# A change to a kernel

A Trainium2 kernel in raw Bass for eight cores. Each change is traced through the code before it is run; then its result is given, and at the end why.

## The inputs

From the reference program:

~~~python
D_MODEL = 1024
BATCH = 1
SEQ = 1024
DEPTH = 1
CHUNK = 64
WINDOW = 128
WIN_CHUNKS = WINDOW // CHUNK
HEAD_DIM = 64
N_Q_HEADS = 8
N_KV_HEADS = 2
Q_PER_KV = N_Q_HEADS // N_KV_HEADS
ATTN_WIDTH = N_Q_HEADS * HEAD_DIM
KV_WIDTH = N_KV_HEADS * HEAD_DIM
ROPE_THETA = 10000.0
CONV_WIDTH = D_MODEL // 2
CONV_K = 3
D_FF = 2816
FFN_RES = 0.5
ALPHA = (2.0 * DEPTH) ** 0.25
BETA = (8.0 * DEPTH) ** -0.25
LN_EPS = 1e-5
N_COND = 9
MAX_OFFSET = 1 << 14
SPLIT_Q = ATTN_WIDTH
SPLIT_K = SPLIT_Q + KV_WIDTH
SPLIT_V = SPLIT_K + KV_WIDTH
SPLIT_CB = SPLIT_V + CONV_WIDTH
SPLIT_CC = SPLIT_CB + CONV_WIDTH
SPLIT_CX = SPLIT_CC + CONV_WIDTH
SPLIT_GA = SPLIT_CX + D_MODEL
IN_WIDTH = SPLIT_GA + D_MODEL
kernel_name = "hybrid_swa_shortconv_macaron_encoder"
~~~

The reference program's inputs, by name, type and shape, before any split over the cores:

~~~text
x: float32 [1, 1024, 1024]
c: float32 [1, 1024]
positions: int32 [1, 1024]
w_cond: float32 [1, 1024, 9216]
b_cond: float32 [1, 9216]
ffn1_w1: float32 [1, 1024, 2816]
ffn1_w3: float32 [1, 1024, 2816]
ffn1_w2: float32 [1, 2816, 1024]
ln1_g: float32 [1, 1024]
ln1_b: float32 [1, 1024]
w_in: float32 [1, 1024, 4352]
attn_sinks: float32 [1, 8]
conv_w: float32 [1, 3, 512]
w_branch_attn: float32 [1, 512, 1024]
w_branch_conv: float32 [1, 512, 1024]
w_out: float32 [1, 1024, 1024]
ln2_g: float32 [1, 1024]
ln2_b: float32 [1, 1024]
ffn2_w1: float32 [1, 1024, 2816]
ffn2_w3: float32 [1, 1024, 2816]
ffn2_w2: float32 [1, 2816, 1024]
ln3_g: float32 [1, 1024]
ln3_b: float32 [1, 1024]
~~~

## The kernel

This version passes the check below. Parts that the changes do not touch are left out, as marked.

~~~python
from contextlib import ExitStack
import concourse.bass as bass
from concourse import mybir
import numpy as np
F32 = mybir.dt.float32
F32R = mybir.dt.float32r
I32 = mybir.dt.int32
ALU = mybir.AluOpType
ACT = mybir.ActivationFunctionType
AX = mybir.AxisListType
P = 128
CORES = 8
D = 1024
# ... lines 14 to 16 left out
HALO = CHUNK
KEYS = HALO + TOK
BAND = 2 * CHUNK
KD = D // P
# ... lines 21 to 24 left out
GROUP = Q_HEADS // KV_HEADS
# ... lines 26 to 37 left out
UNIT = 2048
NB = 512
RAW_SLOTS = 9
# ... lines 41 to 68 left out
MIX_PARTS = [("q", 2), ("gate_b", 2), ("kv", 1), ("gate_c", 2), ("conv_x", 2), ("ma0", 2),
             ("ma1", 2), ("mc0", 2), ("mc1", 2), ("a0", 1), ("c0", 1), ("a1", 1), ("c1", 1),
             ("out", 4)]
MIX = {}
for name_, n_ in MIX_PARTS:
    MIX[name_] = list(range(at_, at_ + n_))
# ... lines 75 to 81 left out
TAIL_PIECES = [(0, 0, 256), (0, 256, 512), (1, 0, 512), (0, 512, 768), (0, 768, 1024),
# ... lines 83 to 85 left out
SPLIT_NO = {w: i for i, w in enumerate(SPLIT)}
# ... lines 87 to 93 left out
START = [("cond", 0), ("cond", 1), ("weight", 0), ("weight", 1), ("cond", 2), ("cond", 3),
         ("weight", 2), ("weight", 3), ("cond", 4), ("cond", 5), ("weight", 4), ("weight", 5),
         ("cond", 6), ("weight", 6), ("weight", 7), ("cond", 7)]
def stream_order():
    order, c = list(START), KD
    after = {}
# ... lines 100 to 102 left out
    for part, n in (("gate_c", 0), ("gate_c", 1), ("conv_x", 0), ("conv_x", 1), ("ma0", 0),
                    ("ma0", 1), ("ma1", 0), ("mc0", 0), ("mc1", 0), ("a1", 0)):
        after[MIX[part][n]] = 1
    after[UP2[1][1]], after[UP2[3][1]], after[DOWN2[4][0]] = 1, 1, 2
    for w in range(N_START, N_WEIGHTS):
        order.append(("weight", w))
        for _ in range(after.get(w, 0)):
            order.append(("cond", c))
            c += 1
    assert c == N_COND_UNITS
    return order
# ... lines 114 to 120 stand in the diff
T_SINK = T_CONV + CONV_K * CONV_TILES
T_INV = T_SINK + Q_HEADS
T_EPS = T_INV + ROPE_HALF
T_HASHALO = T_EPS + 1
T_MASK = T_HASHALO + 1
T_EYE = T_MASK + 1
T_ALL = T_EYE + P
# ... lines 128 to 130 left out
CW3 = float(np.float32(TWO_PI - CW1 - CW2))
ROUND = float(1.5 * 2.0 ** 23)
PI_BELOW = float(np.nextafter(np.float32(np.pi), np.float32(0)))
Y = 4
YH = 6
Y_PARTS = [[(0, 512, Y), (512, 1024, Y + 1)], [(0, 512, Y), (512, 768, Y + 1), (768, 1024, 7)]]
GATE_BANK = [[0, 4] + [0] * (N_CHUNKS - 2), [2] * N_CHUNKS]
# ... lines 138 to 144 stand in the diff
               + [(k, 0, part) for k in range(4, 7) for part in range(2)]
               + [(k, 1, part) for part in range(2) for k in range(4, 7)]
               + [(7, j, part) for j in range(2) for part in range(2)],
# ... lines 148 to 153 stand in the diff
            return ctx.enter_context(nc.semaphore(name))
        at = [nc.sbuf_base + (-nc.sbuf_base) % 32]
        def place(name, shape, dt=F32, offset=None):
            size = 4 * int(np.prod(shape[1:]))
            size += (-size) % 32
            if offset is None:
                offset = at[0]
# ... lines 161 to 163 left out
        raw, _ = place("raw", [P, RAW_SLOTS, UNIT])
        w_hi, _ = place("w_hi", [P, SPLIT_SLOTS, UNIT], F32R)
        w_lo, _ = place("w_lo", [P, RAW_SLOTS, UNIT], F32R, nc.sbuf_base + (-nc.sbuf_base) % 32)
        h_a, _ = place("h_a", [P, KD, 2 * P], F32R)
        h_b, _ = place("h_b", [P, KD, P], F32R)
        h_full, _ = place("h_full", [P, KD, KEYS])
        silu_c, _ = place("silu_c", [P, D])
        xm, _ = place("xm", [P, D])
        pre, _ = place("pre", [P, D])
        ln_rows, _ = place("ln_rows", [P, N_ROWS, D])
        grow, _ = place("grow", [P, D])
        tab, _ = place("tab", [P, T_ALL])
        pos_i, _ = place("pos_i", [P, 2], I32)
        pos_f, _ = place("pos_f", [P, 2])
        mod, _ = place("mod", [P, N_COND, KD])
        base, _ = place("base", [P, 2, KD])
        coef0, _ = place("coef0", [P, 2, KD])
        coef, _ = place("coef", [P, 2, 2, KD])
        gcol, _ = place("gcol", [P, KD])
        gate_col, _ = place("gate_col", [P, 3, KD])
        stats, _ = place("stats", [P, 2, 6 * len(Y_PARTS[1])])
        mv, _ = place("mv", [P, 2, 2])
        std, _ = place("std", [P, 2, 1])
        rstd, _ = place("rstd", [P, 2, 1])
        ang, _ = place("ang", [P, 2, ROPE_HALF])
        turn, _ = place("turn", [P, 2, ROPE_HALF])
        turns, _ = place("turns", [P, 2, ROPE_HALF])
        cos_t, _ = place("cos_t", [P, 2, ROPE_HALF])
        sin_t, _ = place("sin_t", [P, 2, ROPE_HALF])
        nsin_t, _ = place("nsin_t", [P, 2, ROPE_HALF])
        soft, _ = place("soft", [P, 6, Q_HEADS])
        warm, _ = place("warm", [P, 1])
        ones, _ = place("ones", [P, P])
# ... lines 197 to 206 left out
        hi_start, _ = place("hi_start", [P, SPLIT_SLOTS, UNIT], F32R, ffn_end)
# ... lines 208 to 245 left out
        sig_c, _ = place("sig_c", [P, D], F32, t2_at)
        mg_a, _ = place("mg_a", [P, KD, P], F32R, gc_at)
        mg_b, _ = place("mg_b", [P, KD, P], F32R, gch_at)
        mg, _ = place("mg", [P, D], F32, late)
        g_t, o = place("g_t", [P, 2 * len(TAIL), P], F32, ffn_end)
        assert end <= nc.sbuf_usable_end, (end, nc.sbuf_usable_end)
        ps = ctx.enter_context(nc.psum_tensor("ps", [P, 8, NB], F32))
# ... lines 253 to 257 left out
        eye = tab[:, T_EYE:T_EYE + P]
        eye_h = tab[0:HALO, T_EYE:T_EYE + HALO]
        has_halo = tab[:, T_HASHALO:T_HASHALO + 1]
        c_one = grow[0:1, :]
        xh_first = pre[0:HALO, :]
        raw_in = [sem(f"raw_in{i}") for i in range(RAW_SLOTS)]
        tab_in, c_in = sem("tab_in"), sem("c_in")
        xm_in, xh_in, pos_in = sem("xm_in"), sem("xh_in"), sem("pos_in")
        ones_made, c_spread, x_turned, xt_read, xh_kept = (
            sem("ones_made"), sem("c_spread"), sem("x_turned"), sem("xt_read"), sem("xh_kept"))
        tail_in = [sem(f"tail_in{i}") for i in range(len(TAIL_PIECES))]
        stored = sem("stored")
        hi_done, lo_done, cond_done, unit_mm = (sem("hi_done"), sem("lo_done"), sem("cond_done"),
                                                sem("unit_mm"))
        silu_c_done = sem("silu_c_done")
        rows_mm, rows_read = sem("rows_mm"), sem("rows_read")
        coef_done, h_made, h_hi, h_ready = sem("coef_done"), sem("h_made"), sem("h_hi"), sem("h_ready")
        silu_done, gate_moved, gate_sum, silu_h_done, up_moved = (
            sem("silu_done"), sem("gate_moved"), sem("gate_sum"), sem("silu_h_done"), sem("up_moved"))
        g_done, gh_done, g_turned, g_hi, g_ready = (sem("g_done"), sem("gh_done"), sem("g_turned"),
                                                    sem("g_hi"), sem("g_ready"))
        gate_made, grow_mm, grow_ready = sem("gate_made"), sem("grow_mm"), sem("grow_ready")
        y_half, y_moved, var_done, std_done, xn_done, xn_turned = (
            sem("y_half"), sem("y_moved"), sem("var_done"), sem("std_done"), sem("xn_done"),
            sem("xn_turned"))
        varh_done, stdh_done, xnh_done, xnh_turned = (sem("varh_done"), sem("stdh_done"),
                                                      sem("xnh_done"), sem("xnh_turned"))
        hh_made, hh_ready = sem("hh_made"), sem("hh_ready")
        angles_done, trig_done = sem("angles_done"), sem("trig_done")
        q_roped, k_roped, kh_roped, v_read, kv_moved, v_halo = (
            sem("q_roped"), sem("k_roped"), sem("kh_roped"), sem("v_read"), sem("kv_moved"),
            sem("v_halo"))
        qk_turned, qk_read, scores_mm, max_done, exp_done, sums_done, prob_done = (
            sem("qk_turned"), sem("qk_read"), sem("scores_mm"), sem("max_done"),
            sem("exp_done"), sem("sums_done"), sem("prob_done"))
        prob_turned, probt_read, av_mm, at_hi, at_ready = (
            sem("prob_turned"), sem("probt_read"), sem("av_mm"), sem("at_hi"), sem("at_ready"))
        gc_read, gc_moved, cx_moved, u_done, uh_done, gb_read = (
            sem("gc_read"), sem("gc_moved"), sem("cx_moved"), sem("u_done"), sem("uh_done"),
            sem("gb_read"))
        u_turned, ut_read, tap_done, conv_done, cv_hi, cv_ready = (
            sem("u_turned"), sem("ut_read"), sem("tap_done"), sem("conv_done"), sem("cv_hi"),
# ... lines 300 to 306 stand in the diff
        def _(sp):
            def slot_free(s):
                if s >= RAW_SLOTS:
                    kind, n = STREAM[s - RAW_SLOTS]
                    if kind == "weight":
                        sp.wait_ge(unit_mm, n + 1)
                    else:
# ... lines 314 to 318 left out
            sp.dma_start(tab[:, :], table).then_inc(tab_in, 16)
            for s in range(len(STREAM) - len(TAIL)):
                load_unit(s)
                if s == 0:
                    sp.dma_start(xm[:, :], x_main).then_inc(xm_in, 16)
                    sp.dma_start(xh_first, x_halo).then_inc(xh_in, 16)
                if s == len(START):
                    sp.dma_start(pos_i[:, :], pos).then_inc(pos_in, 16)
            def tail_columns(t, lo, hi):
                return t.rearrange("p (t d) -> p t d", d=D)[:, :, lo:hi]
            for w in TAIL:
                slot_free(PLACE[("weight", w)])
            for piece, (i, lo, hi) in enumerate(TAIL_PIECES):
                s = PLACE[("weight", TAIL[i])]
                sp.dma_start(tail_columns(raw[:, s % RAW_SLOTS, :], lo, hi),
                             tail_columns(stream[s], lo, hi)).then_inc(tail_in[piece], 16)
            for n in range(2):
                cols = slice(n * NB, (n + 1) * NB)
                sp.wait_ge(y_ready, n + 1)
                sp.dma_start(out[:, cols], xm[:, cols]).then_inc(stored, 16)
            sp.wait_ge(stored, 32)
        @block.tensor
        def _(pe):
            def products(dst, a, b, hi, lo, first, last):
                pe.matmul(dst, a, hi, start=first, stop=False)
                pe.matmul(dst, b, hi, start=False, stop=False)
                return pe.matmul(dst, a, lo, start=False, stop=last)
            def halo_products(dst, a, hi, lo, first, last):
                pe.matmul(dst, a, hi, start=first, stop=False)
                return pe.matmul(dst, a, lo, start=False, stop=last)
            def split_parts(w, cols):
                return (hi_tile(w)[:, cols],
                        w_lo[:, PLACE[("weight", w)] % RAW_SLOTS, cols])
            def plain_tile(w, kk, bank, k):
                s = PLACE[("weight", w)]
                slot = s % RAW_SLOTS
                if kk == 0:
                    pe.wait_ge(raw_in[slot], 16 * (s // RAW_SLOTS + 1))
                mm = pe.matmul(ps[:, bank, :], h_full[:, k, 0:P],
                               raw[:, slot, kk * NB:(kk + 1) * NB], start=(k == 0),
                               stop=(k == KD - 1))
                if kk == UNIT // NB - 1:
                    mm.then_inc(unit_mm, 1)
            def unit_tile(units, i, kk, bank, width, a, b, halo):
# ... lines 363 to 367 left out
                hi, lo = split_parts(w, slice(kk * width, (kk + 1) * width))
                mm = products(ps[:, bank, 0:width], a[:, k, 0:P], b[:, k, :], hi, lo, first, last)
                if halo is not None:
                    mm = halo_products(ps[:, halo, 0:width], a[:, k, P:2 * P], hi, lo, first, last)
                if kk == depth - 1:
                    mm.then_inc(unit_mm, 1)
# ... lines 374 to 393 left out
            def turn_g(f, j):
# ... lines 395 to 397 left out
                for t in range(FF_CHUNKS[j] // P):
                    cols = slice(t * P, (t + 1) * P)
                    mm = pe.transpose(ps[:, TURN_BANK[f][j], cols], g[:, cols], eye)
                if f == 0:
                    for t in range(FF_CHUNKS[j] // P):
                        mm = pe.transpose(ps[:, TURN_BANK[f][j] + 1, t * HALO:(t + 1) * HALO],
                                          g_h[:, t * P:(t + 1) * P], eye_h)
                mm.then_inc(g_turned, 1)
            def down_unit(f, j, i, own=True, halo=True):
# ... lines 407 to 410 left out
                for n, (c0, c1, bank) in enumerate(Y_PARTS[f]):
                    for t in range(2):
                        tile = 2 * i + t
                        hi, lo = split_parts(w, slice(t * D + c0, t * D + c1))
                        first, last = j == 0 and tile == 0, final and t == 1
                        if own:
                            mm = products(ps[:, bank, 0:c1 - c0], g_a[:, j % 2, tile, 0:P],
                                          g_b[:, j % 2, tile, :], hi, lo, first, last)
                        if halo and f == 0:
                            mm = halo_products(ps[:, YH + n, :], g_a[:, j % 2, tile, P:2 * P],
                                               hi, lo, first, last)
                    if final and own:
                        mm.then_inc(y_half, 1)
                if f == 1 or halo:
                    mm.then_inc(unit_mm, 1)
            def tail_piece(piece):
                i, lo, hi = TAIL_PIECES[piece]
                s = PLACE[("weight", TAIL[i])]
                c0, bank = next((c0, bank) for c0, c1, bank in Y_PARTS[1] if c0 <= lo < c1)
                pe.wait_ge(g_ready, 2 * N_CHUNKS - 1 + i)
                pe.wait_ge(tail_in[piece], 16)
                for t in range(2):
                    mm = pe.matmul(ps[:, bank, lo - c0:hi - c0], g_t[:, 2 * i + t, :],
                                   raw[:, s % RAW_SLOTS, t * D + lo:t * D + hi],
                                   start=False, stop=(i == 1 and t == 1))
                return mm
# ... lines 437 to 445 left out
            def row(bank, col):
                for k in range(KD):
                    mm = pe.transpose(ps[:, bank + k // 4, (k % 4) * P:(k % 4 + 1) * P],
                                      col[:, k:k + 1].broadcast_to([P, P]), eye)
                return mm
            def gate_row(i):
                pe.wait_ge(gate_made, i + 1)
                row(GROW_BANK[i], gate_col[:, i, :]).then_inc(grow_mm, 1)
            def gate_half_row(n):
                pe.wait_ge(gate_made, 3 + n)
                for k in range(4):
                    mm = pe.transpose(ps[:, GROW_BANK[2] + n, k * P:(k + 1) * P],
# ... lines 458 to 463 stand in the diff
                def halo(bank):
                    return bank + 1 if f == 0 else None
                for k, j, part in FIRST_TILES[f]:
                    i, kk = divmod(k, UNIT // NB)
                    units, bank = ((gate[j], GATE_BANK[f][j]), (up[j], UP_BANK[f][j]))[part]
                    ready(k)
                    if units[i] in PLAIN:
                        plain_tile(units[i], kk, bank, k)
                    else:
                        unit_tile(units, i, kk, bank, NB, h_a, h_b, halo(bank))
                for j in range(first, N_CHUNKS):
# ... lines 475 to 480 left out
                    bank = GATE_BANK[f][j]
                    project(gate[j], bank, FF_CHUNKS[j], halo=halo(bank),
# ... lines 483 to 488 left out
                    bank = UP_BANK[f][j]
                    project(up[j], bank, FF_CHUNKS[j], halo=halo(bank))
# ... lines 491 to 502 left out
                            down_unit(f, i, 1)
                        turn_g(f, j)
                last = N_CHUNKS - 1
                down_unit(f, last - 1, 0, halo=False)
                turn_g(f, last)
                if f == 1:
                    last_downs()
# ... lines 510 to 515 stand in the diff
            def turn_norm(i):
                pe.wait_ge(xn_done, i + 1)
                for k in range(KD):
                    mm = pe.transpose(ps[:, k // 4, (k % 4) * P:(k % 4 + 1) * P],
# ... lines 520 to 527 stand in the diff
                mm = pe.matmul(ps[:, C_BANK + n, :], ones[0:1, :], c_one[:, n * NB:(n + 1) * NB],
# ... lines 529 to 536 stand in the diff
                                  xm[:, k * P:(k + 1) * P], eye)
            mm.then_inc(x_turned, 1)
            pe.wait_ge(silu_c_done, 1)
            pe.wait_ge(xh_in, 16)
            for k in range(KD):
# ... lines 542 to 556 stand in the diff
            for k in range(KD):
                mm = pe.transpose(ps[:, 2, k * HALO:(k + 1) * HALO], pre_h[:, k * P:(k + 1) * P],
                                  eye_h)
            mm.then_inc(xnh_turned, 1)
            project_plain(MIX["gate_b"], 0)
            pe.wait_ge(h_ready, KD + KD // 2)
            pe.wait_ge(hh_ready, 1)
            project(MIX["kv"], 4, 2 * P, halo=6)
# ... lines 565 to 568 left out
            for j in range(GROUP):
                pe.transpose(ps[:, 1, j * P:(j + 1) * P], q_r[:, j * P:(j + 1) * P], eye)
            pe.transpose(ps[:, 2, 0:P], k_r[:, :], eye)
            pe.transpose(ps[:, 2, P:P + HALO], k_rh[:, :], eye_h).then_inc(qk_turned, 1)
            pe.wait_ge(gb_read, 1)
            for kk in range(UNIT // NB):
                unit_tile(MIX["conv_x"], 0, kk, 3, NB, h_a, h_b, 0)
# ... lines 576 to 578 left out
            for j in range(GROUP):
                for grp in range(KV_HEADS):
                    dims = slice(grp * HEAD_DIM, (grp + 1) * HEAD_DIM)
                    for n in range(TOK // CHUNK):
                        tokens, band = (slice(n * CHUNK, n * CHUNK + CHUNK),
                                        slice(n * CHUNK, n * CHUNK + BAND))
                        mm = pe.matmul(ps[tokens, SCORE_BANK[grp], j * BAND:(j + 1) * BAND],
                                       q_t[dims, j, tokens], k_t[dims, band], start=True, stop=True)
            mm.then_inc(scores_mm, 1)
            for kk in range(UNIT // NB):
                unit_tile(MIX["conv_x"], 1, kk, 3, NB, h_a, h_b, 0)
# ... lines 590 to 592 left out
            for i in range(CONV_TILES):
                pe.transpose(ps[:, 3, i * P:(i + 1) * P], u[:, i * P:(i + 1) * P], eye)
            for i in range(CONV_TILES):
                pe.transpose(ps[:, 0, i * HALO:(i + 1) * HALO], u_h[:, i * P:(i + 1) * P], eye_h)
            for i in range(CONV_TILES):
                mm = pe.transpose(ps[:, 2, i * P:(i + 1) * P], gate_b[:, i * P:(i + 1) * P], eye)
            mm.then_inc(u_turned, 1)
# ... lines 600 to 602 left out
            for h in range(Q_HEADS):
                mm = pe.transpose(ps[:, 5 + h // GROUP, (h % GROUP) * P:(h % GROUP + 1) * P],
                                  prob[:, h, :], eye)
            mm.then_inc(prob_turned, 1)
# ... lines 607 to 609 left out
            for n, values in enumerate((v_band, v_m)):
                tokens = slice(n * CHUNK, (n + 1) * CHUNK)
                for grp in range(KV_HEADS):
                    dims = slice(grp * HEAD_DIM, (grp + 1) * HEAD_DIM)
                    heads = slice(grp * GROUP, (grp + 1) * GROUP)
                    mm = pe.matmul(ps[dims, 3, :].rearrange("p (h t) -> p h t", h=GROUP)
                                   [:, :, tokens], values[:, dims], prob_t[:, heads, tokens],
                                   start=True, stop=True)
            mm.then_inc(av_mm, 1)
# ... lines 619 to 624 left out
            project(MIX["c0"], 1, NB, cv_a, cv_b)
            project(MIX["a1"], 2, NB, at_a, at_b)
            def turn_merged(n, bank):
                pe.wait_ge(mg_done, n + 1)
                for i in range(4):
                    k = 4 * n + i
                    mm = pe.transpose(ps[:, bank, i * P:(i + 1) * P], mg[:, k * P:(k + 1) * P], eye)
                mm.then_inc(mg_turned, 1)
            def out_unit(i):
                kh, n = divmod(i, 2)
# ... lines 635 to 644 stand in the diff
            project(MIX["c1"], 3, NB, cv_a, cv_b)
# ... lines 646 to 655 stand in the diff
        @block.scalar
        def _(act):
            split = 0
            def highs(upto):
                nonlocal split
                while split < len(SPLIT) and SPLIT[split] < upto:
                    s = PLACE[("weight", SPLIT[split])]
                    act.wait_ge(raw_in[s % RAW_SLOTS], 16 * (s // RAW_SLOTS + 1))
                    if split >= N_START:
                        before = split - (SPLIT_SLOTS if split >= N_START + SPLIT_SLOTS else N_START)
                        act.wait_ge(unit_mm, SPLIT[before] + 1)
# ... lines 667 to 671 left out
            def read_g(f, j):
# ... lines 673 to 681 left out
                hi = copy(g_a[:, j % 2, 0:n, 0:P],
                          ps[:, b, 0:n * P].rearrange("p (t c) -> p t c", c=P))
                if f == 0:
                    hi = copy(g_a[:, j % 2, 0:n, P:P + HALO],
                              ps[:, b + 1, 0:n * HALO].rearrange("p (t c) -> p t c", c=HALO))
                hi.then_inc(g_hi, 1)
            def silu_gate(f, j):
                done, n, b = f * N_CHUNKS + j, FF_CHUNKS[j], GATE_BANK[f][j]
                act.wait_ge(unit_mm, FFN[f][0][j][-1] + 1)
# ... lines 691 to 697 left out
            def silu_halo(j):
# ... lines 699 to 703 left out
                act.wait_ge(unit_mm, UP1[j][-1] + 1)
# ... lines 705 to 749 left out
            def root(i, rows, var, done, std_sem):
                act.wait_ge(var, done)
                act.activation(std[rows, i, :], mv[rows, i, 1:2], ACT.Sqrt, bias=tab[rows, T_EPS:T_EPS + 1])\
                    .then_inc(std_sem, 1)
            def load_root_table():
                act.activation(warm[:, :], tab[:, T_EPS:T_EPS + 1], ACT.Sqrt)
# ... lines 756 to 763 left out
            act.activation(silu_c[:, :].rearrange("p (b n) -> p b n", b=2),
                           ps[:, C_BANK:C_BANK + 2, :], ACT.Silu).then_inc(silu_c_done, 1)
            def read_row(r):
                act.wait_ge(rows_mm, r + 1)
                b = ROW_BANK[r]
                copy(ln_rows[:, r, :].rearrange("p (b n) -> p b n", b=2), ps[:, b:b + 2, :])\
                    .then_inc(rows_read, 1)
            def first_input(k):
                act.wait_ge(coef_done, k + 1)
                act.activation(h_full[:, k, :], h_full[:, k, :], ACT.Identity,
                               bias=coef0[:, 0, k:k + 1], scale=coef0[:, 1, k:k + 1])\
# ... lines 775 to 782 stand in the diff
                     ps[:, X_BANK + n, :].rearrange("p (k t) -> p k t", k=4)).then_inc(xt_read, 1)
            act.wait_ge(x_turned, 2)
# ... lines 785 to 798 stand in the diff
                .then_inc(y_moved, 1)
            modulate(0)
            root(1, slice(0, HALO), varh_done, 1, stdh_done)
            act.wait_ge(xnh_turned, 1)
            for k in range(KD):
                act.activation(h_full[:, k, P:KEYS], ps[:, 2, k * HALO:(k + 1) * HALO], ACT.Identity,
                               bias=coef[:, 0, 1, k:k + 1], scale=coef[:, 0, 0, k:k + 1])\
                    .then_inc(hh_made, 1)
            highs(MIX["gate_c"][0] + 1)
            act.wait_ge(unit_mm, MIX["gate_b"][-1] + 1)
            copy(gate_b[:, :], ps[:, 0, :]).then_inc(gb_read, 1)
            highs(MIX["kv"][-1] + 1 + AHEAD)
            act.wait_ge(unit_mm, MIX["kv"][-1] + 1)
# ... lines 812 to 816 left out
            act.wait_ge(unit_mm, MIX["gate_c"][-1] + 1)
# ... lines 818 to 824 left out
            act.wait_ge(unit_mm, MIX["conv_x"][-1] + 1)
# ... lines 826 to 837 left out
            for i in range(CONV_TILES):
                tap = act.activation(c_t[:, i, :], u_t[:, i, 0:TOK], ACT.Copy,
                                     scale=tab[:, T_CONV + i:T_CONV + i + 1])
# ... lines 841 to 846 left out
            def sigmoid(dst, n, part, bank):
                act.wait_ge(unit_mm, MIX[part][-1] + 1)
                act.activation(dst[:, n * NB:(n + 1) * NB], ps[:, bank, :], ACT.Sigmoid)\
# ... lines 850 to 858 left out
            highs(MIX["c0"][-1] + 1)
# ... lines 860 to 864 left out
            highs(MIX["c1"][-1] + 1)
            sigmoid(sig_c, 1, "mc1", 4)
            load_root_table()
            read_gate_row(1)
            def read_merged(n, bank):
                act.wait_ge(mg_turned, n + 1)
                copy(mg_a[:, 4 * n:4 * n + 4, :], ps[:, bank, :].rearrange("p (i t) -> p i t", i=4))\
                    .then_inc(mg_hi, 1)
# ... lines 873 to 881 stand in the diff
            root(0, slice(0, P), var_done, 3, std_done)
        @block.gpsimd
        def _(pool):
            pool.memset(ones[0:1, :], 1.0).then_inc(ones_made, 1)
            pool.wait_ge(xh_in, 16)
            pool.wait_ge(unit_mm, N_START)
            pool.tensor_copy(xh[:, :], xh_first).then_inc(xh_kept, 1)
        @block.vector
        def _(dve):
            at_unit = len(START)
            step = 0
            def mark(ins):
                nonlocal step
                ins.then_inc(dve_step, 1)
                step += 1
                return step
            def after(n):
                dve.wait_ge(dve_step, n)
            def cond_unit(c):
# ... lines 901 to 903 left out
                for n, (v, k) in enumerate(cond_blocks(c)):
                    row = raw[:, slot, n * D:(n + 1) * D]
                    dve.scalar_tensor_tensor(out=row, in0=row, scalar=1.0, in1=silu_c[:, :],
                                             op0=ALU.mult, op1=ALU.mult,
                                             accum_out=mod[:, v, k:k + 1]).then_inc(cond_done, 1)
            def first_coef(k):
                dve.wait_ge(cond_done, 2 * k + 2)
                dve.tensor_tensor(coef0[:, :, k:k + 1], mod[:, 0:2, k:k + 1], base[:, :, k:k + 1],
                                  ALU.add).then_inc(coef_done, 1)
# ... lines 913 to 918 left out
            def lows(upto):
                nonlocal at_unit
                end = max([PLACE[("weight", w)] for w in range(min(upto, N_WEIGHTS))]) + 1
                while at_unit < end:
                    kind, n = STREAM[at_unit]
                    at_unit += 1
                    if kind == "cond":
# ... lines 926 to 935 left out
            def sum_gate(j):
                n = FF_CHUNKS[j]
                dve.wait_ge(gate_moved, j + 1)
                dve.tensor_tensor(gate_h[:, 0:n], ps[0:HALO, GATE_BANK[0][j] + 1, 0:n], gate_h[:, 0:n],
                                  ALU.add).then_inc(gate_sum, 1)
            def gated(f, j):
                n, done = FF_CHUNKS[j], f * N_CHUNKS + j
                dve.wait_ge(silu_done, done + 1)
                dve.wait_ge(unit_mm, FFN[f][1][j][-1] + 1)
# ... lines 945 to 956 left out
            def split_g(f, j):
# ... lines 958 to 961 left out
                lo = dve.tensor_tensor(g_b[:, s, 0:n, :],
                                       ps[:, b, 0:n * P].rearrange("p (t c) -> p t c", c=P),
                                       g_a[:, s, 0:n, 0:P].bitcast(F32), ALU.subtract)
                if f == 0:
                    lo = dve.tensor_tensor(
# ... lines 967 to 969 left out
                lo.then_inc(g_ready, 1)
            def gate_column(i, factor, first=0, end=KD):
                v = (2, 5, 8)[i]
                dve.wait_ge(cond_done, v * KD + end)
                n = mark(dve.tensor_tensor(gate_col[:, i, first:end], mod[:, v, first:end],
                                           tab[:, T_BCOND + v * KD + first:T_BCOND + v * KD + end],
                                           ALU.add))
                after(n)
                dve.tensor_scalar(gate_col[:, i, first:end], gate_col[:, i, first:end], factor, None,
                                  ALU.mult).then_inc(gate_made, 1)
            def norm_coefs(i, blocks):
                sc, sh = (4, 3) if i == 0 else (7, 6)
                gain = tab[:, T_LN + 2 * i * KD:T_LN + (2 * i + 1) * KD]
                bias = tab[:, T_LN + (2 * i + 1) * KD:T_LN + (2 * i + 2) * KD]
                dve.wait_ge(cond_done, blocks)
                col = lambda v: tab[:, T_BCOND + v * KD:T_BCOND + (v + 1) * KD]
                n = mark(dve.tensor_tensor(gcol[:, :], mod[:, sc, :], col(sc), ALU.add))
                m = mark(dve.tensor_tensor(mod[:, sh, :], mod[:, sh, :], col(sh), ALU.add))
                after(n)
                n = mark(dve.tensor_scalar(gcol[:, :], gcol[:, :], 1.0, None, ALU.add))
                after(n)
                dve.tensor_tensor(coef[:, i, 0, :], gcol[:, :], gain, ALU.mult)
                n = mark(dve.tensor_tensor(coef[:, i, 1, :], gcol[:, :], bias, ALU.mult))
                after(n)
                dve.tensor_tensor(coef[:, i, 1, :], coef[:, i, 1, :], mod[:, sh, :], ALU.add)\
                    .then_inc(coef_done, 1)
            def ffn(f):
# ... lines 997 to 1006 left out
                    split_g(f, j)
                lows(gate[first][-1] + 1 + AHEAD)
                for j in range(first, N_CHUNKS):
                    lows(gate[j][-1] + 1 + AHEAD)
                    if f == 0:
                        sum_gate(j)
                        if j == 3:
# ... lines 1014 to 1021 stand in the diff
                        dve.wait_ge(trig_done, 1)
                        mark(dve.tensor_scalar(nsin_t[:, :, :], sin_t[:, :, :], -1.0, None, ALU.mult))
                    if j == N_CHUNKS - 1:
                        lows(down[j][-1] + 1)
                        if f == 0:
                            split_g(f, j)
                    else:
# ... lines 1029 to 1033 left out
            def angles():
                dve.wait_ge(pos_in, 16)
                n = mark(dve.tensor_copy(pos_f[:, :], pos_i[:, :]))
                after(n)
                for t in range(2):
                    n = mark(dve.tensor_scalar(ang[:, t, :], tab[:, T_INV:T_INV + ROPE_HALF],
                                               pos_f[:, t:t + 1], None, ALU.mult))
                after(n)
                for quarter, dst in ((0.25, turn), (0.0, ang)):
                    n = mark(dve.tensor_scalar(turns[:, :, :], ang[:, :, :], 1.0 / TWO_PI, quarter,
                                               ALU.mult, ALU.add))
                    after(n)
                    n = mark(dve.tensor_scalar(turns[:, :, :], turns[:, :, :], ROUND, -ROUND, ALU.add,
                                               ALU.add))
                    src = ang
                    for part in (CW1, CW2, CW3):
                        after(n)
                        n = mark(dve.scalar_tensor_tensor(out=dst[:, :, :], in0=turns[:, :, :],
                                                          scalar=-part, in1=src[:, :, :],
                                                          op0=ALU.mult, op1=ALU.add))
                        src = dst
                    after(n)
                    if quarter:
                        n = mark(dve.tensor_scalar(dst[:, :, :], dst[:, :, :], quarter * TWO_PI, None,
                                                   ALU.add))
# ... lines 1059 to 1061 left out
                    if quarter:
                        after(mark(last))
                    else:
                        last.then_inc(angles_done, 1)
            def norm_sums(parts):
                for n, (lo, hi, bank, gate, ready, count) in enumerate(parts):
                    cols = slice(lo, hi)
                    dve.wait_ge(grow_ready, gate)
                    dve.wait_ge(ready, count)
                    m = mark(dve.tensor_tensor(pre[:, cols], ps[:, bank, 0:hi - lo],
                                               grow[:, cols], ALU.mult))
                    after(m)
                    m = mark(dve.scalar_tensor_tensor(out=pre[:, cols], in0=xm[:, cols], scalar=ALPHA,
                                                      in1=pre[:, cols], op0=ALU.mult, op1=ALU.add))
                    after(m)
                    m = mark(dve.bn_stats(stats[:, 0, 6 * n:6 * n + 6], pre[:, cols]))
                after(m)
                dve.bn_aggr(mv[:, 0, :], stats[:, 0, 0:6 * len(parts)]).then_inc(var_done, 1)
            def norm_apply(i):
                dve.wait_ge(std_done, i + 1)
                m = mark(dve.reciprocal(rstd[:, 0, :], std[:, 0, :]))
                after(m)
                dve.tensor_scalar(pre[:, :], pre[:, :], mv[:, 0, 0:1], rstd[:, 0, :], ALU.subtract,
                                  ALU.mult).then_inc(xn_done, 1)
            def split_norm(i):
                for n in range(KD // 2):
                    ks = slice(2 * n, 2 * n + 2)
                    dve.wait_ge(h_made, KD * (i + 1) + 2 * n + 2)
                    m = mark(dve.tensor_copy(h_a[:, ks, 0:P], h_full[:, ks, 0:P]))
# ... lines 1091 to 1101 stand in the diff
                a = t1[rows, 0:heads * HEAD_DIM].rearrange("p (h d) -> p h d", d=ROPE_HALF)
                b = t2[rows, 0:heads * HEAD_DIM].rearrange("p (h s d) -> p h s d", h=heads, s=2)
                def over(table, times):
                    return table[rows, t, :].unsqueeze(1).broadcast_to([n, times, ROPE_HALF])
                dve.tensor_tensor(a, src.rearrange("p (h d) -> p h d", d=ROPE_HALF),
                                  over(cos_t, 2 * heads), ALU.mult)
                dve.tensor_tensor(b[:, :, 0, :], halves[:, :, 1, :], over(nsin_t, heads), ALU.mult)
                m = mark(dve.tensor_tensor(b[:, :, 1, :], halves[:, :, 0, :], over(sin_t, heads),
                                           ALU.mult))
                after(m)
                dve.tensor_tensor(dst, t1[rows, 0:heads * HEAD_DIM], t2[rows, 0:heads * HEAD_DIM],
                                  ALU.add).then_inc(done, 1)
            dve.wait_ge(tab_in, 16)
            dve.tensor_copy(base[:, 0, :], tab[:, T_BCOND:T_BCOND + KD])
            dve.tensor_scalar(base[:, 1, :], tab[:, T_BCOND + KD:T_BCOND + 2 * KD], 1.0, None, ALU.add)
            n = mark(dve.tensor_scalar(soft[:, 2, :], tab[:, T_SINK:T_SINK + Q_HEADS], -1.0, None,
                                       ALU.mult))
            after(n)
            dve.wait_ge(silu_c_done, 1)
            halves = [slice(n * NB, (n + 1) * NB) for n in range(2)]
            made = []
            for kind, n in START:
                if kind == "cond":
# ... lines 1125 to 1128 left out
                made = [n] if kind == "cond" else []
                if kind == "weight":
# ... lines 1131 to 1137 left out
            norm_sums([(*Y_PARTS[0][n], 1, y_half, 1 + n) for n in range(2)])
            own = slice(0, HALO)
# ... lines 1140 to 1142 left out
            n = mark(dve.tensor_tensor(banks, ps[own, YH:YH + 2, :], banks, ALU.add))
            after(n)
            n = mark(dve.tensor_tensor(y_s[:, :], y_s[:, :], grow[own, :], ALU.mult))
            after(n)
            n = mark(dve.scalar_tensor_tensor(out=pre_h[:, :], in0=xh[:, :], scalar=ALPHA,
                                              in1=y_s[:, :], op0=ALU.mult, op1=ALU.add))
            after(n)
            for i in range(2):
                n = mark(dve.bn_stats(stats[own, 1, 6 * i:6 * i + 6], pre_h[:, i * NB:(i + 1) * NB]))
# ... lines 1152 to 1156 left out
            dve.tensor_scalar(pre_h[:, :], pre_h[:, :], mv[own, 1, 0:1], rstd[own, 1, :],
                              ALU.subtract, ALU.mult).then_inc(xnh_done, 1)
            split_norm(0)
            dve.wait_ge(unit_mm, MIX["q"][-1] + 1)
# ... lines 1161 to 1168 left out
            dve.wait_ge(unit_mm, MIX["kv"][-1] + 1)
# ... lines 1170 to 1173 left out
            dve.tensor_tensor(k_h[:, :], ps[own, 6, 0:P], kv_s[:, 0:P], ALU.add).then_inc(v_halo, 1)
# ... lines 1175 to 1179 left out
            dve.tensor_tensor(gc_h[:, :], ps[own, 7, :], gc_s[:, :], ALU.add).then_inc(gc_read, 1)
# ... lines 1181 to 1194 left out
            dve.wait_ge(unit_mm, MIX["conv_x"][-1] + 1)
            dve.wait_ge(gc_read, 2)
            dve.tensor_tensor(u[:, :], ps[:, 3, :], gate_c[:, :], ALU.mult).then_inc(u_done, 1)
# ... lines 1198 to 1200 left out
            dve.tensor_tensor(u_h[:, :], u_h[:, :], gc_h[:, :], ALU.mult).then_inc(uh_done, 1)
            lows(MIX["ma1"][0] + 1)
            dve.wait_ge(exp_done, 1)
            n = mark(dve.tensor_tensor(soft[:, 0, :], soft[:, 4, :], soft[:, 5, :], ALU.add))
# ... lines 1205 to 1207 left out
            dve.tensor_scalar(u_t[:, :, 0:CONV_K - 1],
                              ps[:, 0, 0:CONV_TILES * HALO].rearrange("p (i t) -> p i t", t=HALO)
                              [:, :, HALO - CONV_K + 1:HALO], has_halo, None, ALU.mult)\
                .then_inc(ut_read, 1)
            dve.wait_ge(tap_done, 1)
            for tap in range(1, CONV_K):
                for i in range(CONV_TILES):
                    col = T_CONV + tap * CONV_TILES + i
                    n = mark(dve.scalar_tensor_tensor(out=c_t[:, i, :], in0=u_t[:, i, tap:tap + TOK],
                                                      scalar=tab[:, col:col + 1], in1=c_t[:, i, :],
                                                      op0=ALU.mult, op1=ALU.add))
                after(n)
            dve.tensor_tensor(c_t[:, :, :], c_t[:, :, :],
                              ps[:, 2, :].rearrange("p (i t) -> p i t", i=CONV_TILES), ALU.mult)\
# ... lines 1222 to 1227 left out
            residual(0)
            lows(MIX["c0"][-1] + 1)
# ... lines 1230 to 1232 left out
            def merge(n, a, a_bank, c, c_bank):
                cols = slice(n * NB, (n + 1) * NB)
                dve.wait_ge(sig_done, 3 + n)
                dve.wait_ge(unit_mm, MIX[a][-1] + 1)
                dve.tensor_tensor(mg[:, cols], sig_a[:, cols], ps[:, a_bank, :], ALU.mult)
                dve.wait_ge(unit_mm, MIX[c][-1] + 1)
                m = mark(dve.tensor_tensor(mg_t[:, :], sig_c[:, cols], ps[:, c_bank, :], ALU.mult))
                after(m)
                dve.tensor_tensor(mg[:, cols], mg[:, cols], mg_t[:, :], ALU.add).then_inc(mg_done, 1)
            def split_merged(n, bank):
                dve.wait_ge(mg_hi, n + 1)
                dve.tensor_tensor(mg_b[:, 4 * n:4 * n + 4, :],
                                  ps[:, bank, :].rearrange("p (i t) -> p i t", i=4),
                                  mg_a[:, 4 * n:4 * n + 4, :].bitcast(F32), ALU.subtract).then_inc(mg_ready, 1)
            lows(MIX["c1"][-1] + 1)
            merge(0, "a0", 7, "c0", 1)
            lows(MIX["out"][0] + 1)
            split_merged(0, 0)
            merge(1, "a1", 2, "c1", 3)
            lows(MIX["out"][1] + 1)
# ... lines 1253 to 1259 stand in the diff
            norm_sums([(lo, hi, bank, 3 + lo // NB, y_half, 3 + n)
                       for n, (lo, hi, bank) in enumerate(Y_PARTS[1])])
            dve.wait_ge(var_done, 3)
            for cols in halves:
                dve.scalar_tensor_tensor(out=pre[:, cols], in0=pre[:, cols], scalar=mv[:, 0, 0:1],
                                         in1=ln_rows[:, 4, cols], op0=ALU.subtract, op1=ALU.mult)
            dve.wait_ge(std_done, 3)
            m = mark(dve.reciprocal(rstd[:, 0, :], std[:, 0, :]))
            after(m)
            for cols in halves:
                dve.scalar_tensor_tensor(out=xm[:, cols], in0=pre[:, cols], scalar=rstd[:, 0, :],
                                         in1=ln_rows[:, 5, cols], op0=ALU.mult, op1=ALU.add)\
                    .then_inc(y_ready, 1)
# ... lines 1273 to 1276 left out
def ffn_weights(w1, w3, w2, together):
# ... lines 1278 to 1281 left out
    down = np.split(w2.reshape(-1, 2, P, D).transpose(0, 2, 1, 3).reshape(-1, P, UNIT),
                    np.cumsum([n // (2 * P) for n in FF_CHUNKS])[:-1])
    units = []
    pairs = [part[j] for j in range(together) for part in (gate, up)]
    units += [x for group in zip(*pairs) for x in group]
# ... lines 1287 to 1291 left out
def mixer_weights(w_in, w_attn, w_conv, w_out):
# ... lines 1293 to 1295 left out
    ends = np.cumsum([ATTN_WIDTH, 2 * kv, CONV_WIDTH, CONV_WIDTH, CONV_WIDTH, D])
# ... lines 1297 to 1299 left out
    for part, width in ((q[:, pair], NB), (gate_b, NB), (kv_w, 2 * P), (gate_c, NB), (conv_x, NB),
                        (merge_a, NB), (merge_c, NB)):
        for chunk in tiles(part, width):
# ... lines 1303 to 1315 left out
    for s, (kind, n) in enumerate(STREAM):
# ... lines 1317 to 1326 left out
    for core in range(CORES):
# ... lines 1328 to 1351 left out
~~~

## The check

Each version is built for the chip and then run in the instruction-level simulator with its race detector on. The run must end, and the outputs must be finite and agree with the reference within bounds. A version can fail by a data race, a semaphore race, a deadlock, NaN or inf, wrong values, a read of memory that it has not written, or a refusal by the build. The simulator fills memory that was never written with NaN and refuses most reads of bytes that still belong to an earlier tile. The race detector takes semaphore waits and drains, with what follows from them, as order. Queue order serves between TensorE's matmuls and transposes, except in the row-tile case below; on another engine it does not order a compute instruction's write after an earlier compute instruction's read, whatever the distance. It also counts as data races, when nothing orders them, two engines on one PSUM bank and 32-partition quadrant, reads included; two matmuls from different row tiles of one tiling mode into one bank and quadrant; and two Pool instructions in which different Q7 cores both read or both write the same 16 partitions, the cores being counted from each operand's start partition. A wait on an engine's compute instruction covers its earlier compute instructions. Most reads of SBUF or PSUM bytes last written under another tensor's name are refused, padding included.

## Change 1, to the kernel above

~~~diff
--- before.py
+++ after.py
@@ -114,7 +114,6 @@
 STREAM = stream_order()
 PLACE = {u: s for s, u in enumerate(STREAM)}
 N_ROWS = 6
-ROWS_AFTER = {-1: [0, 1], 0: [2, 3], 2: [4, 5]}
 T_BCOND = 0
 T_LN = T_BCOND + N_COND * KD
 T_CONV = T_LN + N_ROWS * KD
@@ -138,7 +137,7 @@
 UP_BANK = [[2, 6] + [2] * (N_CHUNKS - 2), [3] * N_CHUNKS]
 TURN_BANK = [UP_BANK[0], [6] * N_CHUNKS]
 SCORE_BANK = [4, 6]
-ROW_BANK = [0, 2, 0, 2, 0, 2]
+ROW_BANK = [2, 0, 0, 0, 2, 6]
 C_BANK, X_BANK, XH_BANK = 6, 4, 6
 FIRST_TILES = [[(k, 0, part) for k in range(4) for part in range(2)]
                + [(k, 1, part) for part in range(2) for k in range(4)]
@@ -148,6 +147,7 @@
                [(k, 0, part) for k in range(KD) for part in range(2)]]
 GATE_ROW_CHUNK = [4, N_CHUNKS - 1]
 GROW_BANK = [0, 5, 0]
+RESIDUAL_CHUNKS = [2, 3]
 def encoder_block(nc, stream, c_row, x_t, x_main, x_halo, table, pos, out):
     with ExitStack() as ctx:
         def sem(name):
@@ -300,7 +300,7 @@
             sem("cv_ready"))
         sig_done, mg_done, mg_turned, mg_hi, mg_ready = (
             sem("sig_done"), sem("mg_done"), sem("mg_turned"), sem("mg_hi"), sem("mg_ready"))
-        y_ready = sem("y_ready")
+        y_ready, out_part = sem("y_ready"), sem("out_part")
         dve_step = sem("dve_step")
         block = ctx.enter_context(nc.Block())
         @block.sync
@@ -458,6 +458,8 @@
                                       gate_col[:, 2, 4 * n + k:4 * n + k + 1].broadcast_to([P, P]),
                                       eye)
                 mm.then_inc(grow_mm, 1)
+            def ln_row(r):
+                row(ROW_BANK[r], tab[:, T_LN + r * KD:T_LN + (r + 1) * KD]).then_inc(rows_mm, 1)
             def ffn(f, ready):
                 gate, up, down = FFN[f]
                 done, first = f * N_CHUNKS, TOGETHER[f]
@@ -510,6 +512,8 @@
                 else:
                     down_unit(f, last - 1, 1, halo=False)
                     down_unit(f, last, 0, halo=False)
+                    ln_row(0)
+                    ln_row(1)
                     down_unit(f, last - 1, 0, own=False)
                     down_unit(f, last - 1, 1, own=False)
                     down_unit(f, last, 0, own=False)
@@ -520,8 +524,6 @@
                                       pre[:, k * P:(k + 1) * P], eye)
                     if k % 4 == 3:
                         mm.then_inc(xn_turned, 1)
-            def ln_row(r):
-                row(ROW_BANK[r], tab[:, T_LN + r * KD:T_LN + (r + 1) * KD]).then_inc(rows_mm, 1)
             pe.wait_ge(ones_made, 1)
             pe.wait_ge(c_in, 16)
             for n in range(2):
@@ -529,8 +531,6 @@
                                start=True, stop=True)
             mm.then_inc(c_spread, 1)
             pe.wait_ge(tab_in, 16)
-            ln_row(0)
-            ln_row(1)
             pe.wait_ge(xm_in, 16)
             for k in range(KD):
                 mm = pe.transpose(ps[:, X_BANK + k // 4, (k % 4) * P:(k % 4 + 1) * P],
@@ -542,15 +542,12 @@
                 mm = pe.transpose(ps[:, XH_BANK, k * HALO:(k + 1) * HALO],
                                   xh_first[:, k * P:(k + 1) * P], eye_h)
             mm.then_inc(x_turned, 1)
-            for r in range(2, N_ROWS):
-                pe.wait_ge(rows_read, r - 1)
-                ln_row(r)
             pe.wait_ge(xt_read, 3)
             pe.wait_ge(raw_in[PLACE[("weight", 0)]], 16)
             for _ in range(WARM_UP):
                 pe.matmul(ps[:, UP_BANK[0][1], :], eye, silu_c[:, 0:NB], start=True, stop=True)
-            pe.wait_ge(rows_read, N_ROWS)
             ffn(0, lambda k: pe.wait_ge(h_ready, k + 1))
+            pe.wait_ge(rows_read, 2)
             turn_norm(0)
             project_plain(MIX["q"], 3, ready=lambda k: pe.wait_ge(h_made, KD + k + 1))
             pe.wait_ge(xnh_done, 1)
@@ -635,10 +632,14 @@
                 w = MIX["out"][i]
                 pe.wait_ge(mg_ready, kh + 1)
                 pe.wait_ge(lo_done, SPLIT_NO[w] + 1)
-                for kk in range(4):
-                    hi, lo = split_parts(w, slice(kk * NB, (kk + 1) * NB))
-                    mm = products(ps[:, Y + n, :], mg_a[:, 4 * kh + kk, :], mg_b[:, 4 * kh + kk, :],
-                                  hi, lo, kh == 0 and kk == 0, kh == 1 and kk == 3)
+                for c0, c1, bank in Y_PARTS[1][:1] if n == 0 else Y_PARTS[1][1:]:
+                    for kk in range(4):
+                        hi, lo = split_parts(w, slice(kk * NB + c0 % NB, kk * NB + c0 % NB + c1 - c0))
+                        mm = products(ps[:, bank, 0:c1 - c0], mg_a[:, 4 * kh + kk, :],
+                                      mg_b[:, 4 * kh + kk, :], hi, lo, kh == 0 and kk == 0,
+                                      kh == 1 and kk == 3)
+                    if i == 3 and c1 < D:
+                        mm.then_inc(out_part, 1)
                 mm.then_inc(unit_mm, 1)
             pe.wait_ge(sig_done, 3)
             turn_merged(0, 0)
@@ -646,10 +647,18 @@
             pe.wait_ge(sig_done, 4)
             pe.wait_ge(grow_ready, 2)
             out_unit(0)
+            ln_row(2)
             turn_merged(1, 6)
-            for i in range(1, 4):
-                out_unit(i)
+            out_unit(1)
+            pe.wait_ge(rows_read, 3)
+            ln_row(3)
+            out_unit(2)
+            out_unit(3)
+            ln_row(4)
+            ln_row(5)
+            pe.wait_ge(rows_read, 4)
             turn_norm(1)
+            pe.wait_ge(rows_read, N_ROWS)
             ready = {**{k: (h_made, 2 * KD + k + 1) for k in range(KD // 2)},
                      **{k: (h_ready, KD + KD // 2 + k // 2 + 1) for k in range(KD // 2, KD)}}
             ffn(1, lambda k: pe.wait_ge(*ready[k]))
@@ -775,8 +784,6 @@
                     .then_inc(h_made, 1)
                 act.wait_ge(h_made, k + 1)
                 copy(h_a[:, k, 0:KEYS], h_full[:, k, :]).then_inc(h_hi, 1)
-            for r in ROWS_AFTER[-1]:
-                read_row(r)
             act.wait_ge(x_turned, 1)
             for n in range(2):
                 copy(h_full[:, 4 * n:4 * n + 4, 0:P],
@@ -785,14 +792,14 @@
             copy(h_full[:, :, P:KEYS], ps[:, XH_BANK, :].rearrange("p (k t) -> p k t", k=KD))\
                 .then_inc(xt_read, 1)
             act.wait_ge(xt_read, 3)
-            for step, (kind, n) in enumerate(START):
+            for kind, n in START:
                 if kind == "cond":
                     first_input(n)
                 else:
                     highs(n + 1)
-                for r in ROWS_AFTER.get(step, []):
-                    read_row(r)
             ffn(0)
+            read_row(0)
+            read_row(1)
             root(0, slice(0, P), var_done, 1, std_done)
             act.wait_ge(unit_mm, DOWN1[-1][-1] + 1)
             copy(y_s[:, :].rearrange("p (b n) -> p b n", b=2), ps[HALO:P, YH:YH + 2, :])\
@@ -873,9 +880,13 @@
             highs(MIX["a1"][-1] + 1 + AHEAD)
             read_merged(0, 0)
             highs(MIX["out"][0] + 1 + AHEAD)
+            read_row(2)
             read_merged(1, 6)
             highs(MIX["out"][-1] + 1 + AHEAD)
+            read_row(3)
             root(0, slice(0, P), var_done, 2, std_done)
+            read_row(4)
+            read_row(5)
             modulate(1)
             ffn(1)
             read_half_row(1)
@@ -1014,8 +1025,8 @@
                             angles()
                     if j == GATE_ROW_CHUNK[f]:
                         gate_column(2 * f, FFN_RES, 0, KD if f == 0 else KD // 2)
-                    if f == 1 and j == 3:
-                        residual(1)
+                    if f == 1 and j in RESIDUAL_CHUNKS:
+                        residual(1, halves[RESIDUAL_CHUNKS.index(j)])
                     lows(up[j][-1] + 1 + (1 if f == 1 and j == N_CHUNKS - 1 else AHEAD))
                     gated(f, j)
                     if f == 0 and j == 4:
@@ -1091,11 +1102,13 @@
                     after(m)
                     dve.tensor_tensor(h_b[:, ks, :], h_full[:, ks, 0:P], h_a[:, ks, 0:P].bitcast(F32),
                                       ALU.subtract).then_inc(h_ready, 1)
-            def residual(i):
+            def residual(i, cols=slice(0, D)):
                 dve.wait_ge(xn_done, i + 1)
-                m = mark(dve.tensor_tensor(xm[:, :], pre[:, :], ln_rows[:, 2 * i, :], ALU.mult))
+                dve.wait_ge(rows_read, 2 * i + 2)
+                m = mark(dve.tensor_tensor(xm[:, cols], pre[:, cols], ln_rows[:, 2 * i, cols],
+                                           ALU.mult))
                 after(m)
-                mark(dve.tensor_tensor(xm[:, :], xm[:, :], ln_rows[:, 2 * i + 1, :], ALU.add))
+                mark(dve.tensor_tensor(xm[:, cols], xm[:, cols], ln_rows[:, 2 * i + 1, cols], ALU.add))
             def rope(src, dst, rows, t, heads, done):
                 n = rows.stop
                 halves = src.rearrange("p (h s d) -> p h s d", h=heads, s=2)
@@ -1253,7 +1266,9 @@
             split_merged(1, 6)
             norm_coefs(1, 64)
             lows(MIX["out"][-1] + 1 + AHEAD)
-            norm_sums([(*Y_PARTS[0][n], 2, unit_mm, MIX["out"][2 + n] + 1) for n in range(2)])
+            norm_sums([(*part, 2, *ready) for part, ready in
+                       zip(Y_PARTS[1], ((unit_mm, MIX["out"][2] + 1), (out_part, 1),
+                                        (unit_mm, MIX["out"][3] + 1)))])
             norm_apply(1)
             split_norm(1)
             ffn(1)
~~~

### Trace

1. The diff, hunk by hunk.
- `ROWS_AFTER` is removed. `ROW_BANK` becomes `[2, 0, 0, 0, 2, 6]`, and each row takes two banks.
- `RESIDUAL_CHUNKS = [2, 3]` is new, as is semaphore `out_part`.
- `ln_row` moves above `ffn`. Rows 0 and 1 are issued in the tail of `ffn(0)`, and rows 2 to 5 around the `out` units.
- The early `ln_row` calls and the old `rows_read` waits are removed. New waits are for 2, 3, 4 and `N_ROWS`.
- `out_unit` splits columns by `Y_PARTS[1]`: banks 4, 5 and 7.
- ACT moves its `read_row` calls.
- DVE's `residual` takes columns and waits on `rows_read`. The mixer's `norm_sums` uses three parts.

2. Names and scope. `ln_row` uses `row`, which is defined before it and before `ffn`. `halves`, used in DVE's `ffn`, closes over the list `halves = [slice(n * NB, (n + 1) * NB) for n in range(2)]`, set before `ffn` is called. The `halves` inside `rope` is local to it. ACT's lost loop variable `step` has no printed use left.

3. Removed start block: which order went with it? PE still executes `pe.wait_ge(tab_in, 16)` before the x transposes, so ACT's `x_turned` wait still implies that the table has arrived. The old wait for `N_ROWS` before `ffn(0)` protected banks 0 to 3 from pending row reads. No row is now written there before `ffn(0)`, so nothing needs that protection. Banks 4 to 6 are covered by `pe.wait_ge(xt_read, 3)`.

4. Rows 0 and 1 in the tail of `ffn(0)`. Row 0 writes banks 2 and 3, row 1 banks 0 and 1. Banks 2 and 3 last held `turn_g(f, last)`, which `read_g` and `split_g` read. The wait on `g_ready` inside `down_unit(f, last, 0, halo=False)` is in left-out lines 407 to 410, but that unit's `g_a` and `g_b` operands are among what those reads produce. Banks 0 and 1 last held the gate of chunk 5, or gate row 0. The gate was read before `gated` could feed `turn_g`; the placement of gate row 0 is left out. The accumulators are banks 4 and 5 and, for the halo, 6 and 7, none of which these two rows touch.

5. The readers. ACT runs `ffn(0)`, `read_row(0)`, `read_row(1)`, then `root`. PE raises `rows_mm` to 2 without waiting on those reads, then waits for `rows_read` 2 before `turn_norm(0)` writes banks 0 and 1. The q projection on bank 3 and the halo transposes on bank 2 come after the same wait. There is no cycle: ACT waits only on PE instructions ahead of PE's own wait.

6. `out_unit` by hand. i=0: kh=0, n=0, so the part (0,512,4), slice `kk*512 .. kk*512+512`. i=1: n=1, parts (512,768,5) and (768,1024,7). For kk=3 the slices are 1536..1792 and 1792..2048, within `UNIT` 2048. i=2 closes bank 4. i=3 closes bank 5, whose last matmul raises `out_part` to 1, then bank 7, whose last matmul raises `unit_mm`. Each matmul stays in one bank with fp32 output. The start flags fall on kh=0, kk=0, once per bank, so the `first_mm` zero regions of banks 5 and 7 do not meet.

7. May unit 1 write bank 7, which held `a0`? `merge(0, "a0", 7, "c0", 1)` reads it on DVE, and `mg_done`, the turn, `mg_hi` and `mg_ready` follow. `pe.wait_ge(mg_ready, kh + 1)` with kh=0 covers that read. Bank 5 had gate row 1, covered by `pe.wait_ge(grow_ready, 2)`.

8. Rows 2 and 3. Row 2 writes banks 0 and 1 after `out_unit(0)`. Bank 0 was read by `read_merged(0, 0)` and `split_merged(0, 0)`, bank 1 by `merge(0, ...)`; `mg_ready` at 1 covers all three. Row 3 reuses both banks behind `pe.wait_ge(rows_read, 3)`. ACT does `read_row(2)` before `read_merged(1, 6)`, and PE has row 2 before `turn_merged(1, 6)`, so the orders agree. `turn_norm(1)` is behind `rows_read` 4.

9. Row 4 writes banks 2 and 3, which `merge(1, "a1", 2, "c1", 3)` read. `mg_ready` at 2, waited in `out_unit(2)`, covers that.

10. Row 5 has `ROW_BANK[5] = 6`. In `row`, the target is `ps[:, bank + k // 4, ...]`: k=0..3 write bank 6, and k=4..7 write bank 7, columns 0 to 511. Bank 6 is free, since `split_merged(1, 6)` preceded `mg_ready` 2. Bank 7, however, holds output columns 768..1024, finished by `out_unit(3)`. Who reads them, and when? DVE's third part: `dve.wait_ge(unit_mm, MIX["out"][3] + 1)`, then `tensor_tensor(pre[:, cols], ps[:, bank, 0:hi - lo], ...)` with bank 7 and 256 columns.

11. Does anything hold PE between them? The sequence is `out_unit(3)`, `ln_row(4)`, `ln_row(5)`, with no wait inside `ln_row` or `row`. The first wait after them is `rows_read` 4, which is too late and concerns ACT. DVE's read becomes possible only once `out_unit(3)` completes, while PE proceeds straight to row 4's and row 5's transposes. DVE also has the first two parts to work through. Nothing orders the bank 7 read with the row 5 write, on any schedule. By the Trainium skill's PSUM page, a TensorE write and a VectorE read of one bank and quadrant must be kept apart, and here the same words are also overwritten, so the sums for columns 768..1024 would be replaced by norm-row values.

12. Remaining places. Three-part stats fill 18 of `6 * len(Y_PARTS[1])` = 18 columns. `residual(1)` waits for `rows_read` 4, its two rows. The final reads of rows 4 and 5 follow `rows_read` 6 through PE's wait before `ffn(1)` and `y_half`. `out_part` has one increment and one wait. No deadlock appears: ACT's `read_row(4)` and `read_row(5)` come after `root`'s wait for `var_done` 2, which DVE reaches without them, and PE's `turn_norm(1)` needs only rows 2 and 3 read.

13. Weighing. Steps 10 and 11 give one certain fault: row 5's second half goes into bank 7 while the mixer output there still awaits DVE, unordered. Wrong values would be its consequence, but the race detector meets the unordered pair first. The forecast is a data race on PSUM bank 7 between PE's `ln_row(5)` and DVE's third `norm_sums` part.

Verdict before the run: it fails with a data race (chance of passing: 3 in 100).

### Result

The version failed with a data race.

~~~text
PsumBankConflict: PSUM bank conflict (core 0): DVE READ(ps) and the earlier PE WRITE(ps) both use PSUM bank 7, partitions 0-31, and nothing orders them: the earlier instruction is PE instruction #1203 and engine DVE is only synchronized with PE instructions through #1187.
Prior Instruction I-1782 :  PE Matmult out=[dt.float32@ps_set+3968:[[4096, 128], [1, 128]]] in=[dt.float32@tab_60_set+175:[[303, 128], [1, 128]], dt.float32@tab_60_set+119:[[303, 128], [0, 128]]] start_tensor_calc=True stop_tensor_calc=True is_transpose=True tile_size=(128, 128) tile_position=(0, 0)  update:S[rows_mm]++1
Current Instruction I-3418 : DVE TensorTensor wait:S[unit_mm]>=58 out=[dt.float32@pre_57_set+768:[[1024, 128], [1, 256]]] in=[dt.float32@ps_set+3584:[[4096, 128], [1, 256]], dt.float32@grow_59_set+768:[[1024, 128], [1, 256]]] op=AluOpType.mult  update:S[dve_step]++1
~~~

## Trying a fix

Steps 10 and 11 found it. PE #1203, at `ps` word 3968, is the last transpose of `ln_row(5)`, in bank 7. DVE's `S[unit_mm]>=58` read at 3584 reaches only PE #1187, the end of `out_unit(3)`. PE must wait until that read is done; `var_done` 2 already follows it.

~~~diff
--- before.py
+++ after.py
@@ -656,4 +656,5 @@
             out_unit(3)
             ln_row(4)
+            pe.wait_ge(var_done, 2)
             ln_row(5)
             pe.wait_ge(rows_read, 4)
~~~

`bn_aggr` raises `var_done` to 2 after all three `norm_sums` reads, so row 5 comes after the bank 7 read. The new risk is a deadlock, but DVE and ACT need only the four `out` units and rows 2 and 3 to get there, all ahead of the wait; `turn_norm(1)` already waited for a later DVE result. A second fault in `ffn(1)` or the split residual may still be hidden, though the printed waits cover both. Chance of passing: 90 in 100.

The patched version passed the check.

The run confirms that `pe.wait_ge(var_done, 2)` orders bank 7 and that the feared deadlock is absent; the patched version was not run on a chip. The patch cures the fault and keeps the whole change. It gives up the overlap of row 5 with DVE's norm sums, and it orders more than the bank 7 read needs, since the wait also takes in the statistics up to `bn_aggr`.

## Why change 1 failed

The deciding rule comes from the check and the Trainium skill's PSUM page: accesses by two engines to one PSUM bank and quadrant must be ordered, whichever columns they touch. Before the change the rows used banks 0 to 3 at the start of the kernel, and the mixer output stayed in banks 4 and 5, so no row could meet it.

A chip can be harmed too (not run): the page reports a collision error and wrong reads when the accesses overlap, and a read that comes after row 5's write finds row values in place of the sums.

The trace in hindsight. The forecast before the first run was right, by the true cause, and steps 10 and 11 decided it. Step 4 rested on left-out lines for the `g_ready` wait in `down_unit` and for where gate row 0 is issued. The patched version keeps rows 0 and 1 in that tail with the same banks and passes, which settles those doubts for the check. It also keeps the three-part sums and `out_part`, which step 12 had closed.

To carry over. When rows are moved to another point of a kernel and given new banks, expand the bank index over the helper's whole loop (`bank + k // 4`), and for every bank reached find the wait that covers its last reader. Do this most carefully where the same change has put a live result in a bank that used to be free there.
